# A change to a kernel

A Trainium2 kernel in raw Bass. Each change is traced through the code before it is run; then its result is given, and at the end why.

## The inputs

From the reference program:

~~~python
D_MODEL = 1024
BATCH = 1
SEQ = 1024
DEPTH = 1
CHUNK = 64
N_META = 16
HEAD_DIM = 64
SB_HEADS = 8
SWA_HEADS = 8
SWA_KV_HEADS = 2
SWA_GROUP = SWA_HEADS // SWA_KV_HEADS
SB_WIDTH = SB_HEADS * HEAD_DIM
SWA_WIDTH = SWA_HEADS * HEAD_DIM
SWA_KV_WIDTH = SWA_KV_HEADS * HEAD_DIM
MIX_WIDTH = SB_WIDTH + SWA_WIDTH
IN_WIDTH = 3 * SB_WIDTH + SWA_WIDTH + 2 * SWA_KV_WIDTH
IN_SPLITS = (SB_WIDTH, 2 * SB_WIDTH, 3 * SB_WIDTH, 3 * SB_WIDTH + SWA_WIDTH,
             3 * SB_WIDTH + SWA_WIDTH + SWA_KV_WIDTH)
SB_BLOCK = 128
WINDOW = 128
WINDOW_CHUNKS = WINDOW // CHUNK
ROPE_THETA = 10000.0
PEER_HEADS = 8
PEER_N_KEYS = 128
PEER_N_EXPERTS = PEER_N_KEYS * PEER_N_KEYS
PEER_KEY_DIM = 128
PEER_HALF = PEER_KEY_DIM // 2
PEER_TOPK = 16
PEER_TOKEN_BLOCK = 128
RMS_EPS = 1e-6
kernel_name = 'hybrid_stickbreak_swa_sink_peer_block'
_drawn_inputs = setup_inputs
def setup_inputs(seed: int = 0) -> dict:
    key = jax.random.key(seed)
    ks = jax.random.split(key, 16)
    f32 = jnp.float32
    nrm = lambda k, shape, s: jax.random.normal(k, shape, f32) * s
    return {
        'x': nrm(ks[0], (BATCH, SEQ, D_MODEL), 1.0),
        'meta_tokens': nrm(ks[1], (N_META, D_MODEL), 1.0),
        'ln_mix': 1.0 + nrm(ks[2], (DEPTH, D_MODEL), 0.02),
        'w_in': nrm(ks[3], (DEPTH, D_MODEL, IN_WIDTH), D_MODEL ** -0.5),
        'sb_out_norm': 1.0 + nrm(ks[4], (DEPTH, SB_WIDTH), 0.02),
        'swa_out_norm': 1.0 + nrm(ks[5], (DEPTH, SWA_WIDTH), 0.02),
        'sinks': nrm(ks[6], (DEPTH, SWA_HEADS), 0.5),
        'w_out': nrm(ks[7], (DEPTH, MIX_WIDTH, D_MODEL), MIX_WIDTH ** -0.5),
        'ln_ffn': 1.0 + nrm(ks[8], (DEPTH, D_MODEL), 0.02),
        'peer_query': nrm(ks[9], (DEPTH, D_MODEL, PEER_HEADS * PEER_KEY_DIM), D_MODEL ** -0.5),
        'peer_sub_keys': nrm(ks[10], (DEPTH, PEER_HEADS, 2, PEER_N_KEYS, PEER_HALF), PEER_HALF ** -0.5),
        'expert_u': nrm(ks[11], (DEPTH, PEER_N_EXPERTS, D_MODEL), D_MODEL ** -0.5),
        'expert_v': nrm(ks[12], (DEPTH, PEER_N_EXPERTS, D_MODEL), 0.1),
        'final_norm': 1.0 + nrm(ks[13], (D_MODEL,), 0.02),
    }
def setup_inputs(seed=0):
    import zlib
    import numpy as np
    out = dict(_drawn_inputs(seed))
    spreads = {}
    factors = {'sb_out_norm': 17.387,
     'swa_out_norm': 16.875,
     'sinks': 8.0,
     'ln_ffn': 30.244,
     'final_norm': 7.559}
    for name, (base, spread) in spreads.items():
        noise = np.random.default_rng([zlib.crc32(name.encode()), seed]).standard_normal(out[name].shape)
        drawn = base * np.exp(spread * noise) if base else spread * noise
        out[name] = __import__('jax').numpy.asarray(drawn.astype(out[name].dtype))
    for name, factor in factors.items():
        out[name] = (out[name] * factor).astype(out[name].dtype)
    return out
~~~

## The kernel

This version passes the check below. Parts that the changes do not touch are left out, as marked.

~~~python
from contextlib import ExitStack
import numpy as np
import concourse.bass as bass
from concourse import mybir
F32 = mybir.dt.float32
U32 = mybir.dt.uint32
ALU = mybir.AluOpType
ACT = mybir.ActivationFunctionType
AX = mybir.AxisListType
P = 128
D = 1024
SEQ = 1024
META = 16
HD = 64
HEADS = 8
PAIRS = HEADS // 2
DC = D // P
NT = SEQ // P
L = SEQ + META
QKW = 3 * P
VW = HEADS * HD + P
CHUNK = 64
WIN = META + 3 * CHUNK
PREV = META + CHUNK
KCOLS = META + CHUNK + SEQ
# ... lines 26 to 34 left out
GRP = 2
NG = K // GRP
HALF = P // GRP
# ... lines 38 to 42 left out
    _at += _na * _nb
NC = _at
LEAD, NL = [], 0
for _a0, _na, _nb in ((0, 1, 8), (1, 1, 4), (2, 1, 2), (3, 1, 2), (4, 4, 1)):
# ... lines 47 to 54 stand in the diff
FIRST_AT = 11
LATE = {0: (1, group_units(1, 4)), 1: (2, group_units(2, 2)), 3: (3, group_units(3, 2))}
LATE_OF = (0, 1, 1, 3, 3)
LATE_STEP = {0: (3, 2), 1: (2, 1), 3: (3, 2)}
LATE_AT = {f: [28 + LATE_STEP[f][0] * u // LATE_STEP[f][1] for u in range(len(units))]
           for f, (g, units) in LATE.items()}
LOGS, SOFT, LATER = 2, 4, 4
WEIGHTS = {f: LOGS + (step if each > 1 else 2 * step) for f, (step, each) in LATE_STEP.items()}
Z_BANKS = (2, 4, 5, 3)
ZB = len(Z_BANKS)
LKB = 6
def since(start, each, b, first):
    start += sum(each(LATE_OF[i]) for i in range(first))
    return each(first) * b + (start - each(first) * first)
def unit_base(b, first):
    return since(len(FIRST_UNITS), lambda f: len(LATE[f][1]), b, first)
def add_base(b, first):
    return since(sum(j < NT for _, j in FIRST_UNITS), lambda f: sum(j < NT for _, j in LATE[f][1]), b, first)
def out_base(b, first):
    return since(0, lambda f: LATE[f][1][-1][0] + 1, b, first)
def loads_of(f, m, units=None):
    return sum(1 + (j == NT) for _, j in LATE[f][1][m:units:LKB])
def late_units(first, group):
    return [u for u, at in enumerate(LATE_AT[first]) if at == group]
# ... lines 79 to 82 left out
UNIT_KINDS = [(m, p) for p in range(PAIRS) for m in (QA, KA, VA)] + [(KV, 0), (KV, 1)] + [(QB, p) for p in range(PAIRS)]
# ... lines 84 to 90 left out
NH = NF + 4
SPARE = NF + 11
STB = 4
# ... lines 94 to 103 left out
STREAM_GROUPS = ([0, 1, 2, 4, 6, 7, 8, 9, 12, 21, 23, 33, 35, 37]
# ... lines 105 to 114 left out
    return sum(len(parts) for parts in PARTS[:t]) + i + 1
# ... lines 116 to 127 left out
    BEFORE.append(max((at for at in range(max(0, _G - NB), _G) if SLOT[at] == SLOT[_G]), default=None))
# ... lines 129 to 139 left out
        self.engine, self.semaphore, self.n = engine, semaphore, 0
# ... lines 141 to 149 left out
def block_program(nc, x, meta, w_chunks, w_v, consts, rope_cs, w_out, sinks, ln_ffn, fnorm,
                  w_query, keys_t, experts, out):
    with ExitStack() as ctx:
# ... lines 153 to 158 left out
        def parts(region, sizes):
            at, views = 0, []
# ... lines 161 to 164 left out
        def grid(view, a):
            return view.rearrange("p (a n) -> p a n", a=a)
        ps = ctx.enter_context(nc.psum_tensor("ps", [P, 8, 512], F32))
        cst = sb("cst", C_ALL)
        ident = cst[:, C_ID:C_ID + P]
        negtri = cst[:, C_TRI:C_TRI + P]
        negones = cst[:, C_ONES:C_ONES + P]
# ... lines 172 to 177 left out
        lnmix = cst[:, C_LNM:C_LNM + DC]
        ident64 = cst[:, C_ID64:C_ID64 + HALF]
# ... lines 180 to 186 left out
        xnT = r_uv[:, 2 * D:8 * D].rearrange("p (b c n) -> p b c n", b=SEQ // GW - 1, c=DC)
        xn0_v, vall_v, units_v, xt_v = parts(r_uv[:, 8 * D:], [DC * (GW + META), 3 * VW, 2 * D, 4 * D])
        xn0, vall = grid(xn0_v, DC), grid(vall_v, 3)
# ... lines 190 to 192 left out
        faz_v, fw_v = parts(units_v, [2 * GW * 2, 2 * GW * 2])
        faz, fw = grid(faz_v, 2), grid(fw_v, 2)
        r_wo = sb("r_wo", DC * D)
# ... lines 196 to 202 stand in the diff
        h2cur = sb("h2cur", D)
        wchunk = ([grid(r_wo[:, D * u:D * u + D], DC) for u in range(DC)]
                  + [grid(r_wq[:, D * u:D * u + D], DC) for u in range(5, DC)]
                  + [grid(hnrep[:, u, :], DC) for u in range(2)] + [grid(h2cur[:, :], DC), stream_chunk])
        vprev = sb("vprev", P)
# ... lines 208 to 221 left out
        hnT = grid(sq_v, DC)
# ... lines 223 to 240 left out
        lq = grid(lq_v, 2)
        lkv += parts(sq_v, [2 * P] * (LKB - 2))
        lsp_v, lacc_v, lo_v = parts(ssb_v, [2 * 512, 512, 512])
        lsp, lacc, lo = lsp_v.rearrange("p (u h n) -> p u h n", u=2, h=2), grid(lacc_v, 2), grid(lo_v, 2)
# ... lines 245 to 250 left out
        facc = ssb_v[:, 2 * 512:4 * 512].rearrange("p (u h n) -> p u h n", u=2, h=2)
        fo = grid(qT_v[:, 512:1024], PAIRS)
        q_first, (k_first_v,) = grid(hnn, PAIRS), parts(r_wk[:, TOP_AT:], [PAIRS * (GW + META)])
        k_first = grid(k_first_v, PAIRS)
# ... lines 255 to 281 left out
        lvm_dram = scratch("lvm_dram", [META, PAIRS, P])
        consts_in, side_in, wv_in = sem("consts_in"), sem("side_in"), sem("wv_in")
# ... lines 284 to 287 left out
        v_summed, v_kept, zeroed = sem("v_summed"), sem("v_kept"), sem("zeroed")
        side_out, v_out, kf_out = sem("side_out"), sem("v_out"), sem("kf_out")
# ... lines 290 to 299 left out
        lz_half, lz_ready, llog_ready, lsp_ready, ltri_done, lacc_ready, lw_ready, lw_used = (
            sem("lz_half"), sem("lz_ready"), sem("llog_ready"), sem("lsp_ready"), sem("ltri_done"),
            sem("lacc_ready"), sem("lw_ready"), sem("lw_used"))
# ... lines 303 to 328 left out
        def gate(eng, name, semaphore, value):
            eng.wait_ge(semaphore, value)
            eng.sem_inc(passed[name], 1)
# ... lines 332 to 334 left out
        def _(sp_eng):
# ... lines 336 to 339 left out
            def load_chunk(c):
                m, p, t0, t1 = CHUNKS[c]
                e.dma_start(chunk_home(c), w_chunks[PAIRS * m + p]).then_inc(chunk_in[CHUNK_HOME[c]], 16)
            rope_of = rope_cs.rearrange("p (a n) -> p a n", a=2)
            load_x(0)
            e.dma_start(cst[:, :], consts).then_inc(consts_in, 16)
# ... lines 346 to 350 left out
                load_x(c + 1)
                if c == 4:
                    e.dma_start(cs_of[:, :, :], rope_of[:, :, 0:WIN]).then_inc(tile_in, 16)
# ... lines 354 to 360 stand in the diff
            e.dma_start(lnb[:, :], ln_ffn.partition_broadcast(P)).then_inc(side_in, 16)
            e.dma_start(hs[:, :], x[0:P, :]).then_inc(hs_in, 16)
            e.sem_inc(h2_free, 1)
            def store_piece(i):
# ... lines 365 to 367 left out
                if m == KA and tb == 0:
                    e.dma_start(lkv_dram[:, p, 0:2, 0:P], grid(k_first[:, p, 0:GW], 2)).then_inc(kf_out, 16)
                    e.dma_start(lkm_dram[:, p, :], k_first[:, p, GW:GW + META]).then_inc(kf_out, 16)
                elif m == KV and tb == 0:
                    e.dma_start(kb_dram[:, 0:GW], kb_first).then_inc(kb_out, 16)
                elif m != QA or tb:
                    s = STAGED.index(i)
                    of, out_ = stage[s % STB], stage_out[s % STB]
                    if m == KV and p == 0:
                        e.dma_start(kb_dram[:, t0:t0 + GW], of).then_inc(out_, 16)
                    elif m == KV:
                        e.dma_start(vb_dram[t0:t0 + GW, :].rearrange("(n p) c -> p n c", p=P), grid(of, 2)).then_inc(out_, 16)
                    elif m == QB and tb == 0:
                        e.dma_start(qb_dram[:, 1, p, :], of[:, 0:P]).then_inc(out_, 16)
                    elif m == QB:
                        e.dma_start(qb_dram[:, 2 * tb:2 * tb + 2, p, :], grid(of, 2)).then_inc(out_, 16)
                    elif m == QA:
                        e.dma_start(lq_dram[:, p, t0:t0 + GW], of).then_inc(out_, 16)
                    else:
                        half = P * (m == VA)
                        e.dma_start(lkv_dram[:, p, 2 * tb:2 * tb + 2, half:half + P], grid(of, 2)).then_inc(out_, 16)
            def stored(n):
                for m in range(STB):
                    e.wait_ge(stage_out[m], 16 * sum(i < n for i in STAGED[m::STB]))
            def load_window(t):
                t0 = P * t - CHUNK
                e.dma_start(qb_v, qb_dram[:, t, :, :].rearrange("p i n -> p (i n)")).then_inc(tile_in, 16)
                e.dma_start(kbcur[:, META:WIN], kb_dram[:, t0:t0 + 3 * CHUNK]).then_inc(tile_in, 16)
                e.dma_start(cs_of[:, :, META:WIN], rope_of[:, :, META + P * t:WIN + P * t]).then_inc(tile_in, 16)
                e.dma_start(vprev[META:PREV, :], vb_dram[t0:t0 + CHUNK, :]).then_inc(tile_in, 16)
# ... lines 398 to 402 left out
            for s in range(NS + 1):
# ... lines 404 to 414 left out
                    for c in (4, 5, 6, 7, 0, 1, 2, 3):
                        e.dma_start(wout[:, c, :], w_out[:, c, :]).then_inc(wout_in, 16)
                if s == 13:
# ... lines 418 to 424 stand in the diff
                    e.wait_ge(proj_summed, 11)
                    for c in range(DC):
                        e.dma_start(wq[:, c, :], w_query[:, c, :]).then_inc(wq_in, 16)
                for p in range(PAIRS):
# ... lines 429 to 431 left out
                if s == 21:
# ... lines 433 to 437 left out
                    e.wait_ge(fo_out, 16 * PAIRS)
# ... lines 439 to 450 left out
            def late_moves(b, first):
# ... lines 452 to 469 left out
                at = NG * b + (11 if b else 16)
                for u, (i, j) in enumerate(units):
                    m = u % LKB
                    if u >= 2:
                        piece_moves(at, NG * b + load_group(first, u))
                        at = NG * b + load_group(first, u)
# ... lines 476 to 486 left out
                    else:
                        e.dma_start(grid(lkv[m][:, 0:META], 1), lkm_dram[:, pair_of(i), :]).then_inc(lkv_in[m], 16)
# ... lines 489 to 541 left out
            for h in range(2):
                e.wait_ge(out_ready, NT + h)
                cols = slice(D // 2 * h, D // 2 * h + D // 2)
# ... lines 545 to 547 left out
        def _(pool):
            g = nc.gpsimd
            g.memset(vprev[:, :], 0.0).then_inc(zeroed, 1)
            g.memset(kbcur[:, META:META + CHUNK], 0.0).then_inc(zeroed, 1)
# ... lines 552 to 557 left out
            for u, (p, j) in enumerate(FIRST_UNITS):
                if j < NT:
                    r, c0, own = extent(0, j)
                    gate(pool, "pool", ltri_done, u + 1)
                    add_to(facc[:, p % 2, :, :], lsp[:, u % 2, :, :], c0, own).then_inc(lacc_ready, 1)
            def late_add(b, first, u):
                g_, units = LATE[first]
                i, j = units[u]
                if j < NT:
                    r, c0, own = extent(g_, j)
                    gate(pool, "pool", ltri_done, unit_base(b, first) + u + 1)
# ... lines 569 to 575 stand in the diff
            def add_group(b, late, u):
                at = NG * b + LATE_AT[late][u] + LATER + 4
                return LATE_AT[late][u] + LATER + (3 if NARROW <= at < WIDE else 4)
# ... lines 579 to 605 left out
        def _(act):
# ... lines 607 to 613 left out
            def rsqrt_of(r, sums, n):
                link(a.activation(r, sums, ACT.Ln, scale=1.0 / n, bias=epscol[0:r.shape[0], :]))
                return a.activation(r, r, ACT.Exp, scale=-0.5)
# ... lines 617 to 621 left out
            def square_rows(k):
                n = TILES[k]
                rows = P if n < NT else META
                act.wait_ge(x_in[n], 16)
                link(a.activation(pT_v[0:rows, D * (k % 2):D * (k % 2) + D], xt_of[n][0:rows, :], ACT.Square,
                                  accum_out=nssq[0:rows, k:k + 1]))
                rsqrt_of(nr[0:rows, k:k + 1], nssq[0:rows, k:k + 1], D).then_inc(squared, 1)
            def keep_values(k):
# ... lines 630 to 640 stand in the diff
                    a.activation(own_values, ps[0:rows, 6, 0:P], ACT.Copy).then_inc(v_kept, 1)
            for k in range(5):
                square_rows(k)
            def keep_piece(i):
                m, p, tb, c = PIECES[i]
                scale = QSCALE if m in (QA, QB) else 1.0
                w = GW + META if m == KA and tb == 0 else GW
                sums = piece_sums(i, w)
                if tb == 0 and m in (QA, KA):
                    into = (q_first if m == QA else k_first)[:, p, :]
# ... lines 651 to 658 left out
                if m == QB and tb == 0:
                    a.activation(qb[:, p, :], sums[:, 0:P], ACT.Copy, scale=scale)
                    into, sums = into[:, 0:P], sums[:, P:GW]
                if m == KV and tb == 0:
                    a.activation(kbcur[:, META + CHUNK:WIN], sums[:, 0:P], ACT.Copy)
                    a.activation(kbcur[:, 0:META], piece_sums(i, GW + META)[:, GW:GW + META], ACT.Copy)
                a.activation(into, sums, ACT.Copy, scale=scale).then_inc(proj_kept, 1)
            def unit_logs(u, az, z):
# ... lines 667 to 688 stand in the diff
                if u >= 3:
                    gate(act, "act", ltri_done, ub + u - 2)
                    gate(act, "act", lacc_ready, add_base(b, first) + sum(x < NT for _, x in LATE[first][1][:u - 2]))
                act.wait_ge(lz_ready, ub + u + 1)
                unit_logs(u, lsp3[u % 3][0:r, :, c0:GW], bank(u, r, c0))
            def late_weights(b, first, u):
                ub = unit_base(b, first)
                r, c0, own_ = extent(LATE[first][0], LATE[first][1][u][1])
                if u >= 2:
                    gate(act, "act", lw_used, ub + u - 1)
                act.wait_ge(ltri_done, ub + u + 1)
                a.activation(lw[u % 2][0:r, :, c0:GW], bank(u, r, c0), ACT.Exp).then_inc(lw_ready, 1)
            def tile_step(step, t):
                if step == "exp":
                    act.wait_ge(max_ready, t + 1)
                    for h in range(HEADS):
                        a.activation(ssb[:, h, :], ssb[:, h, :], ACT.Exp, bias=nmx[:, h:h + 1],
                                     accum_out=rs[:, h:h + 1])
                    a.activation(se, se, ACT.Exp).then_inc(exp_ready, 1)
                elif step == "pT":
                    for i in range(2):
                        act.wait_ge(pt_done, 4 * t + i + 1)
                        last = a.activation(pT_of(t)[0][0:PREV, 4 * i:4 * i + 4, :],
                                            grid(ps[0:PREV, 2 + i, :], 4), ACT.Copy)
                    last.then_inc(pt_kept_a, 1)
                elif step == "ob":
                    act.wait_ge(ob_done, t + 1)
                    a.activation(sq[:, 4:8, :], grid(ps[:, 6, :], 4), ACT.Square)
                    a.activation(ob[:, :, :], grid(ps[:, 6, :], 4), ACT.Copy).then_inc(ob_kept, 1)
                elif step == "oa":
                    if t == 0:
                        act.wait_ge(oa_first, PAIRS)
# ... lines 721 to 743 left out
                elif step == "q0":
                    act.wait_ge(qT_done, 1)
                    a.activation(qT[:, 0, :], ps[:, 7, 0:P], ACT.Copy).then_inc(q0_kept, 1)
                elif step == "key0":
                    act.wait_ge(key0_read, 1)
                    a.activation(s_all[:, 0, :], ps[:, 1, 0:P], ACT.Copy)
                    a.activation(s_all[:, PH, :], ps[:, 7, 0:P], ACT.Copy).then_inc(key0_kept, 1)
# ... lines 751 to 762 left out
                elif step[0] == "gexp":
                    h0, h1 = PARTS[t][step[1]]
                    act.wait_ge(gate_in, part_number(t, step[1]))
                    a.activation(gn[:, TOPK * h0:TOPK * h1], gn[:, TOPK * h0:TOPK * h1], ACT.Exp).then_inc(gate_exp, 1)
            at0 = {9: ["exp", ("V", 0)], 10: ["pT"], 11: [("V", 1)], 13: [("V", 2)], 14: ["ob"], 16: ["ob_r2"], 19: ["oa", "r2"],
                   20: ["h2sq"], 22: ["hnT"], 23: ["q0", "key0"], 25: [("gexp", 0)]}
            for s in range(NS + 1):
# ... lines 770 to 793 left out
                if FIRST_AT <= s < FIRST_AT + DC:
                    c = (4, 5, 6, 7, 0, 1, 2, 3)[s - FIRST_AT]
                    if s == FIRST_AT:
                        act.wait_ge(wout_in, 16 * DC)
# ... lines 798 to 800 left out
            at = {5: "exp", 8: "pT", 10: "ob", 11: "oa", 13: "r2", 16: "h2sq", 19: "hnT", 24: ("qT", 0),
# ... lines 802 to 840 left out
        def _(dve):
# ... lines 842 to 863 left out
            def keep_turned(k):
                n = TILES[k]
                rows = P if n < NT else META
                if n < 2 or n == NT:
                    at = P * n if n < NT else GW
                    into = xn0[:, :, at:at + rows]
# ... lines 870 to 872 left out
                for c in range(0, DC, 4):
# ... lines 874 to 886 left out
            def softplus(u, sp, az, z, c0, own_):
                i = v.scalar_tensor_tensor(out=sp[:, :, c0:GW], in0=z, scalar=0.0, in1=az, op0=ALU.max, op1=ALU.add)
                if own_:
                    link(i)
# ... lines 891 to 898 stand in the diff
                if u >= 2:
# ... lines 900 to 906 stand in the diff
                v.tensor_copy(fo[:, p, :], ps[:, 7, base + P:base + GW]).then_inc(oa_first, 1)
            def late_softplus(b, first, u):
                g, units = LATE[first]
                r, c0, own_ = extent(g, units[u][1])
                sp = lsp3[u % 3][0:r, :, :]
                dve.wait_ge(llog_ready, unit_base(b, first) + u + 1)
                softplus(u, sp, sp[:, :, c0:GW], bank(u, r, c0), c0, own_)
            def late_out(b, first, i):
                if i >= 2:
                    dve.wait_ge(lo_out[i % 2], 8 * (out_base(b, first) + i - i % 2))
                dve.wait_ge(lw_used, unit_base(b, first) + last_of(first, i) + 1)
                v.tensor_copy(lo[:, i % 2, :], ps[:, 6, GW * (i % 2):GW * (i % 2) + GW]).then_inc(lo_ready, 1)
            def spread(into, of, n0, n1):
                for q in range(GRP):
                    for j in range(GRP):
                        last = v.tensor_copy(
                            into[HALF * q:HALF * q + HALF, n0:n1].rearrange("p (m j) -> p m j", j=GRP)[:, :, j],
                            of[HALF * j:HALF * j + HALF, n0:n1].rearrange("p (m q) -> p m q", q=GRP)[:, :, q])
                return last
            def repeat_rows():
                for q in range(GRP):
                    for j in range(GRP):
                        last = v.tensor_copy(hnrep[HALF * q:HALF * q + HALF, j, :], hnn[HALF * j:HALF * j + HALF, :])
# ... lines 930 to 972 left out
            def tile_step(step, t):
                if step == "rope":
                    k0 = META if t else 0
# ... lines 976 to 1107 left out
            at = {2: "rope", 4: "mask", 6: "norm", 8: "pT", 14: "r2", 15: "h2", 17: "hn", 33: ("scores", 0), 34: ("numbers", 0),
# ... lines 1109 to 1128 left out
            for s in range(max(at0) + 1):
                c = s - FIRST_AT
                if c in (4, 8):
                    dve.wait_ge(lw_used, len(FIRST_UNITS) * c // 8)
# ... lines 1133 to 1137 left out
                if s in at0:
                    if at0[s] == ("open", 0):
                        dve.wait_ge(kf_out, 16 * 2 * PAIRS)
# ... lines 1141 to 1215 left out
        def _(pe):
            t_ = nc.tensor
            pe.sem_inc(rows_used, NB)
            pe.wait_ge(consts_in, 16)
            def idle_products(n):
                for _ in range(n):
                    t_.matmul(ps[:, 7, 0:P], ident, ident, start=True, stop=True)
            def turn_rows(k):
                n = TILES[k]
                rows = P if n < NT else META
# ... lines 1226 to 1228 left out
                for c in range(DC):
                    last = t_.transpose(ps[:, 2 + 2 * (k % 2) + c // 4, P * (c % 4):P * (c % 4) + rows],
                                        xt_of[n][0:rows, P * c:P * c + P], ident[0:rows, 0:rows])
                last.then_inc(turned, 1)
            def sum_values(k):
                at, rows = ((0, P), (P, P), (GW, META))[k]
                if k == 0:
                    pe.wait_ge(wv_in, 16)
                    pe.wait_ge(rope_done, 1)
                else:
# ... lines 1239 to 1252 stand in the diff
                if CHUNK_START[c] == i:
                    gate(pe, "pe", chunk_in[CHUNK_HOME[c]], 16 * chunk_loads(c))
                if i in (0, 4, NF):
# ... lines 1256 to 1264 left out
                if i >= NH:
                    at = STREAM_GROUPS[i - NH]
# ... lines 1267 to 1269 left out
                    for b in range(STREAM_BLOCKS):
                        if after <= NG * b + SSQ_AT[b] < at:
                            gate(pe, "pe", h2_ready, b + 2)
                        if after <= NG * b + KEYS_AT < at:
                            gate(pe, "pe", key_kept, 4 * b + 8)
                w = chunk_home(c)
                if m == VA or (m, p) == (KV, 1):
                    for u in range(2):
                        for c in range(DC):
                            last = t_.matmul(piece_sums(i)[:, P * u:P * u + P], xnT[:, tb - 1, c, P * u:P * u + P],
                                             w[:, c, :], start=c == 0, stop=c == DC - 1)
                else:
                    width = GW + META if tb == 0 and m in (KA, KV) else GW
                    for c in range(DC):
# ... lines 1284 to 1295 stand in the diff
                                 stop=not own and rest == GW, skip_group_check=True)
                if own:
                    last = t_.matmul(bank(u, r, c0, rest), ident, maskneg.unsqueeze(1).to_broadcast([P, 2, P]),
                                     start=False, stop=rest == GW, skip_group_check=True)
                if rest < GW:
                    last = t_.matmul(bank(u, r, rest), negones[:, 0:r], acc[:, :, rest:GW], start=False, stop=True,
                                     skip_group_check=True)
                last.then_inc(ltri_done, 1)
            def unit_weigh(out, c0, r, values, w, start, stop):
                for h in range(2):
# ... lines 1306 to 1315 stand in the diff
                    if u == 0:
                        gate(pe, "pe", pt_kept_a, 1)
                        gate(pe, "pe", pt_kept_v, 1)
# ... lines 1319 to 1325 stand in the diff
                gate(pe, "pe", lsp_ready, u + 1)
# ... lines 1327 to 1332 stand in the diff
                if u == len(FIRST_UNITS) // 2:
                    gate(pe, "pe", oa_first, 2)
# ... lines 1335 to 1342 stand in the diff
                r, c0, own = extent(g, j)
                ub = unit_base(b, first)
                m = u % LKB
                if h == 0:
                    if u < ZB:
# ... lines 1348 to 1353 left out
                    before = sum(loads_of(LATE_OF[k], m) for k in range(first)) - each * first
                    gate(pe, "pe", lkv_in[m], 16 * each * b + 16 * (before + loads_of(first, m, u + 1)))
                    if u >= ZB:
# ... lines 1357 to 1363 stand in the diff
                r, c0, own = extent(g, j)
                gate(pe, "pe", lsp_ready, unit_base(b, first) + u + 1)
                if c0 + own < GW:
                    gate(pe, "pe", lacc_ready, add_base(b, first) + sum(x < NT for _, x in units[:u]))
                unit_later(u, r, c0, own, lsp3[u % 3], lacc)
            def late_weigh(b, first, u):
# ... lines 1370 to 1374 left out
                gate(pe, "pe", lw_ready, unit_base(b, first) + u + 1)
                unit_weigh(ps[:, 6, GW * (i % 2):GW * (i % 2) + GW], c0, r, lkv[u % LKB][:, P:2 * P], lw[u % 2],
                           j == 2 * g + 1, j == NT)
            def tile_step(step, t):
                if step == "turn":
                    k0 = META if t else 0
                    if t == 0:
                        pe.wait_ge(zeroed, 2)
                        pe.wait_ge(proj_kept, 1 + PAIRS)
# ... lines 1384 to 1391 left out
                    t_.matmul(ps[:, 2 if t else 7, k0:WIN], perm, kbcur[:, k0:WIN], start=True, stop=True)
                    t_.matmul(ps[:, 6, :], perm, qb_v, start=True, stop=True).then_inc(turn_done, 1)
# ... lines 1394 to 1411 left out
                elif step == "pv":
                    pe.wait_ge(pt_kept_a, t + 1)
                    pe.wait_ge(pt_kept_v, t + 1)
                    if t == 0:
                        pe.wait_ge(v_kept, 3)
# ... lines 1417 to 1437 left out
                elif step[0] == "mix":
                    i = step[1]
                    c0, c1 = step[2:] or (0, 4)
                    pe.wait_ge(wout_scaled, 1 if i >= 2 else 2 if c1 == 2 else 3)
# ... lines 1442 to 1466 left out
                elif step[0] == "query":
                    h = step[1]
                    if h == 0:
                        pe.wait_ge(wq_in, 16 * DC)
                    c0, c1 = step[2:] or (0, DC)
# ... lines 1472 to 1479 left out
                elif step == "key0":
                    pe.wait_ge(q0_kept, 1)
                    pe.wait_ge(proj_kept, NF + 3)
                    for i in range(2):
                        rows = slice(HD * i, HD * i + HD)
                        last = t_.matmul(ps[:, (1, 7)[i], 0:P], qT[rows, 0, :], keysT[rows, 0, :], start=True, stop=True)
                    last.then_inc(key0_done, 1)
                elif step[0] == "keys":
# ... lines 1488 to 1490 left out
                    for i, bank in KEY_PARTS[step[1]]:
                        rows = slice(HD * (i // 2), HD * (i // 2) + HD)
                        if bank == 7 and t == 0:
                            gate(pe, "pe", key0_kept, 1)
                        for h in range(1 if t == 0 and step[1] == 0 else 0, 4):
                            last = t_.matmul(ps[:, bank, P * h:P * h + P], qT[rows, 4 * (i % 2) + h, :],
                                             keysT[rows, 4 * (i % 2) + h, :], start=True, stop=True)
                        last.then_inc(key_done, 1)
            at0 = {7: ["turn"], 8: ["scores"], 9: [("V", 0)], 10: ["pT"], 11: [("V", 1)], 13: [("V", 2)], 14: ["pv"],
                   15: ["ob_sum", ("mix", 2)], 16: [("mix", 3)], 18: [("mix", 0, 0, 2), ("mix", 1, 0, 2)],
                   19: ["ssq", ("mix", 0, 2, 4), ("mix", 1, 2, 4)], 22: ["hnT"],
                   23: [("query", 0), ("query", 1, 0, 2), "key0", ("query", 1, 2, DC), ("query", 2), ("query", 3), ("query", 4), ("keys", 0)],
# ... lines 1503 to 1506 left out
            idle_products(6)
            for s in range(NS + 1):
                c = s - FIRST_AT
# ... lines 1510 to 1522 stand in the diff
                    if step[0] == "V":
                        sum_values(step[1])
                    else:
# ... lines 1526 to 1530 left out
            at = {1: ["turn"], 3: ["scores"], 7: ["pT"], 9: ["pv"], 10: [("mix", 0)], 11: [("mix", 1)], 12: ["ssq", ("mix", 2)],
                  13: [("mix", 3)], 18: ["hnT"], 29: [("keys", 1)]}
            at.update({20 + h: [("query", h)] for h in range(PH)})
            at[25].append(("keys", 0))
# ... lines 1535 to 1571 left out
def constants():
# ... lines 1573 to 1586 left out
    c[:, C_WM:C_WM + WIN] = np.where(seen & (part != 1), 0, NEG)
    c[:, C_WM + WIN:C_WM + 2 * WIN] = np.where(seen, 0, NEG)
    return c
def rope_table():
    f = np.float32
    half = HD // 2
    freq = f(10000.0) ** (-np.arange(half, dtype=f) / f(half))
    position = np.concatenate([np.arange(META), np.zeros(CHUNK), np.arange(META, L)]).astype(f)
    angle = (position[None, :] * np.tile(freq, P // half)[:, None]).astype(f)
    sign = np.where(np.arange(P) % HD < half, f(-1), f(1))[:, None]
    return np.concatenate([np.cos(angle), sign * np.sin(angle)], axis=1).astype(f)
def kernel(x, meta_tokens, ln_mix, w_in, sb_out_norm, swa_out_norm, sinks, w_out, ln_ffn, peer_query,
# ... lines 1599 to 1601 left out
    def rows(w):
        return w.reshape(-1, P, w.shape[-1]).transpose(1, 0, 2)
    w_in, w_out = np.asarray(w_in)[0], np.asarray(w_out)[0]
    width = HEADS * HD
    order = np.arange(width).reshape(2, PAIRS, HD).transpose(1, 0, 2).reshape(-1)
    qa, ka, va, qb, kb, vb = np.split(w_in, [width, 2 * width, 3 * width, 4 * width, 4 * width + P], axis=1)
    qb = qb[:, order]
    w_chunks = np.stack([rows(m[:, P * i:P * i + P]) for m in (qa, ka, qb, va) for i in range(PAIRS)] + [rows(kb), rows(vb)])
    w_out = np.concatenate([w_out[:width], w_out[width:][order]])
    gains = np.concatenate([np.asarray(sb_out_norm)[0], np.asarray(swa_out_norm)[0][order]])
    consts = constants()
    consts[:, C_GAIN:C_GAIN + 8] = gains.reshape(8, P).T
    consts[:, C_LNM:C_LNM + DC] = np.asarray(ln_mix)[0].reshape(DC, P).T
# ... lines 1615 to 1621 stand in the diff
        ("experts", np.concatenate([np.asarray(expert_u)[0], np.asarray(expert_v)[0]], axis=1)),
    ]
    nc = bacc.Bacc("TRN2", target_bir_lowering=False, num_devices=1, dynamic_dma_scratch_size=4096)
    arrays, args = {}, []
    for name, array in given:
        arrays["in_" + name] = np.ascontiguousarray(array)
# ... lines 1628 to 1632 left out
~~~

## The check

Each version is built for the chip and then run in the instruction-level simulator with its race detector on. The run must end, and the outputs must be finite and agree with the reference within bounds. A version can fail by a data race, a semaphore race, a deadlock, NaN or inf, wrong values, a read of memory that it has not written, or a refusal by the build. The simulator fills memory that was never written with NaN and refuses most reads of bytes that still belong to an earlier tile.

## Change 1, to the kernel above

~~~diff
--- before.py
+++ after.py
@@ -47,8 +47,11 @@
     LEAD.append((_a0, _na, _nb, NL))
     NL += _na * _nb
 GW = 2 * P
+FAR = P // PAIRS
 def group_units(g, pairs):
     return [(i, j) for i in range(pairs) for j in list(range(2 * g + 1, -1, -1)) + [NT]]
+def meta_rows(p):
+    return slice(FAR * p, FAR * p + META)
 def extent(g, j):
     return (P if j < NT else META), (P if j == 2 * g + 1 else 0), (P if 2 * g <= j < NT else 0)
 FIRST_UNITS = [(p, j) for c in (0, 2) for j in (1, 0, NT) for p in (c, c + 1)]
@@ -196,7 +199,7 @@
         wout = grid(r_wo[:, :], DC)
         r_wq = sb("r_wq", DC * D)
         wq = grid(r_wq[:, :], DC)
-        wv = grid(r_wq[:, 0:DC * VW], DC)
+        wv = r_wq[:, 0:DC * VW].rearrange("p (c i n) -> p c i n", c=DC, i=PAIRS)
         stream_chunk = grid(sb("stream_chunk", D)[:, :], DC)
         hnrep_v = sb("hnrep", GRP * D)
         hnrep = grid(hnrep_v[:, :], GRP)
@@ -354,7 +357,7 @@
             load_chunk(7)
             e.dma_start(sinkb[:, :], sinks.partition_broadcast(P)).then_inc(side_in, 16)
             load_chunk(8)
-            e.dma_start(wv[:, :, :], w_v).then_inc(wv_in, 16)
+            e.dma_start(grid(r_wq[:, 0:DC * VW], DC), w_v).then_inc(wv_in, 16)
             for c in range(9, NF + 2):
                 load_chunk(c)
             e.dma_start(keysT[:, :, :], keys_t).then_inc(side_in, 16)
@@ -418,7 +421,8 @@
                     e.wait_ge(v_kept, 3)
                     for p in range(PAIRS):
                         e.dma_start(lkv_dram[:, p, 0:2, P:2 * P], vall[:, 0:2, P * p:P * p + P]).then_inc(v_out, 16)
-                    e.dma_start(lvm_dram[:, :, :].rearrange("m i n -> m (i n)"), vall[0:META, 2, 0:512]).then_inc(v_out, 16)
+                    for p in range(PAIRS):
+                        e.dma_start(lvm_dram[:, p, :], vall[meta_rows(p), 2, 0:P]).then_inc(v_out, 16)
                     e.dma_start(vb_dram[0:P, :], vown[:, :]).then_inc(side_out, 16)
                     e.dma_start(vb_dram[P:2 * P, :], vall[:, 1, 512:VW]).then_inc(side_out, 16)
                     e.wait_ge(v_summed, 3)
@@ -569,7 +573,7 @@
                     add_to(lacc, lsp3[u % 3], c0, own).then_inc(lacc_ready, 1)
             gate(pool, "pool", turned, NT + 1)
             gate(pool, "pool", side_out, 16 * 2)
-            gate(pool, "pool", v_out, 16 * 5)
+            gate(pool, "pool", v_out, 16 * 2 * PAIRS)
             gate(pool, "pool", v_summed, 3)
             gate(pool, "pool", proj_summed, NF)
             gate(pool, "pool", lw_used, len(FIRST_UNITS))
@@ -630,11 +634,12 @@
                 n, rows = ((0, P), (1, P), (2, META))[k]
                 act.wait_ge(v_summed, k + 1)
                 if k == 2:
-                    far, cut = ps[HALF:HALF + META, 6, :], VW // 2
-                    a.activation(vall[0:META, 2, 0:cut], ps[0:META, 6, 0:cut], ACT.Copy)
-                    a.activation(vall[0:META, 2, cut:512], far[:, 0:512 - cut], ACT.Copy)
                     act.wait_ge(zeroed, 2)
-                    a.activation(vprev[0:META, :], far[:, 512 - cut:VW - cut], ACT.Copy).then_inc(v_kept, 1)
+                    for p in range(PAIRS):
+                        a.activation(vall[meta_rows(p), 2, 0:P], ps[meta_rows(p), 6, 0:P], ACT.Copy)
+                    for p in range(PAIRS):
+                        last = a.activation(vprev[0:META, FAR * p:FAR * p + FAR], ps[meta_rows(p), 6, P:P + FAR], ACT.Copy)
+                    last.then_inc(v_kept, 1)
                 else:
                     a.activation(vall[0:rows, n, 0:512], ps[0:rows, 7, :], ACT.Copy)
                     own_values = (vown[:, :], vall[:, 1, 512:VW])[k]
@@ -667,22 +672,24 @@
                 link(a.activation(az, z, ACT.Abs))
                 link(a.activation(az, az, ACT.Exp, scale=-1.0))
                 a.activation(az, az, ACT.Ln, bias=1.0).then_inc(llog_ready, 1)
-            def bank(u, r, c0):
-                return grid(ps[0:r, Z_BANKS[u % ZB], :], 2)[:, :, c0:GW]
+            def bank(u, r, c0, r0=0):
+                return grid(ps[r0:r0 + r, Z_BANKS[u % ZB], :], 2)[:, :, c0:GW]
             def first_logs(u):
                 p, j = FIRST_UNITS[u]
                 r, c0, own_ = extent(0, j)
                 if u >= 2:
                     gate(act, "act", lsp_ready, u - 1)
                 act.wait_ge(lz_ready, u + 1)
-                unit_logs(u, grid(faz[0:r, u % 2, :], 2)[:, :, c0:GW], bank(u, r, c0))
+                r0 = FAR * p * (j == NT)
+                unit_logs(u, grid(faz[r0:r0 + r, u % 2, :], 2)[:, :, c0:GW], bank(u, r, c0, r0))
             def first_weights(u):
                 p, j = FIRST_UNITS[u]
                 r, c0, own_ = extent(0, j)
                 if u >= 2:
                     gate(act, "act", lw_used, u - 1)
                 act.wait_ge(ltri_done, u + 1)
-                a.activation(grid(fw[0:r, u % 2, :], 2)[:, :, c0:GW], bank(u, r, c0), ACT.Exp).then_inc(lw_ready, 1)
+                r0 = FAR * p * (j == NT)
+                a.activation(grid(fw[r0:r0 + r, u % 2, :], 2)[:, :, c0:GW], bank(u, r, c0, r0), ACT.Exp).then_inc(lw_ready, 1)
             def late_logs(b, first, u):
                 ub = unit_base(b, first)
                 r, c0, own_ = extent(LATE[first][0], LATE[first][1][u][1])
@@ -891,8 +898,8 @@
                     i = v.tensor_tensor(sp[:, :, c0:c0 + P], sp[:, :, c0:c0 + P],
                                         mask01.unsqueeze(1).to_broadcast([P, 2, P]), ALU.mult)
                 i.then_inc(lsp_ready, 1)
-            def bank(u, r, c0):
-                return grid(ps[0:r, Z_BANKS[u % ZB], :], 2)[:, :, c0:GW]
+            def bank(u, r, c0, r0=0):
+                return grid(ps[r0:r0 + r, Z_BANKS[u % ZB], :], 2)[:, :, c0:GW]
             def first_softplus(u):
                 p, j = FIRST_UNITS[u]
                 r, c0, own_ = extent(0, j)
@@ -900,7 +907,9 @@
                     gate(dve, "dve", ltri_done, u - 1)
                     gate(dve, "dve", lacc_ready, sum(x < NT for _, x in FIRST_UNITS[:u - 1]))
                 dve.wait_ge(llog_ready, u + 1)
-                softplus(u, lsp[0:r, u % 2, :, :], grid(faz[0:r, u % 2, :], 2)[:, :, c0:GW], bank(u, r, c0), c0, own_)
+                r0 = FAR * p * (j == NT)
+                softplus(u, lsp[r0:r0 + r, u % 2, :, :], grid(faz[r0:r0 + r, u % 2, :], 2)[:, :, c0:GW],
+                         bank(u, r, c0, r0), c0, own_)
             def first_out(p):
                 base = GW * (p % 2)
                 v.tensor_copy(oa[:, p, :], ps[:, 7, base:base + P])
@@ -1239,14 +1248,14 @@
                     pe.wait_ge(v_kept, k)
                 if k == 2:
                     for c in range(DC):
-                        for i in range(2):
-                            last = t_.matmul(ps[HALF * i:HALF * i + META, 6, 0:VW // 2], xn0[:, c, at:at + META],
-                                             wv[:, c, VW // 2 * i:VW // 2 * i + VW // 2], start=c == 0, stop=c == DC - 1)
+                        for i in range(PAIRS):
+                            last = t_.matmul(ps[meta_rows(i), 6, 0:VW // PAIRS], xn0[:, c, at:at + META],
+                                             wv[:, c, i, :], start=c == 0, stop=c == DC - 1)
                 else:
-                    for bank, c0, w in ((7, 0, 512), (6, 512, P)):
+                    for bank, c0, w in ((7, 0, P), (6, P, FAR)):
                         for c in range(DC):
-                            last = t_.matmul(ps[0:rows, bank, 0:w], xn0[:, c, at:at + rows], wv[:, c, c0:c0 + w],
-                                             start=c == 0, stop=c == DC - 1)
+                            last = t_.matmul(grid(ps[0:rows, bank, 0:PAIRS * w], PAIRS), xn0[:, c, at:at + rows],
+                                             wv[:, c, :, c0:c0 + w], start=c == 0, stop=c == DC - 1)
                 last.then_inc(v_summed, 1)
             def sum_piece(i):
                 m, p, tb, c = PIECES[i]
@@ -1284,12 +1293,12 @@
                         tokens = xnT[:, tb - 1, c, :] if tb else xn0[:, c, 0:width]
                         last = t_.matmul(piece_sums(i, width), w[:, c, :], tokens, start=c == 0, stop=c == DC - 1)
                 last.then_inc(proj_summed, 1)
-            def bank(u, r, c0, c1=GW):
-                return grid(ps[0:r, Z_BANKS[u % ZB], :], 2)[:, :, c0:c1]
-            def unit_scores(u, h, r, c0, k, q):
+            def bank(u, r, c0, c1=GW, r0=0):
+                return grid(ps[r0:r0 + r, Z_BANKS[u % ZB], :], 2)[:, :, c0:c1]
+            def unit_scores(u, h, opens, r, c0, k, q, r0=0):
                 rows = slice(HD * h, HD * h + HD)
-                t_.matmul(bank(u, r, c0)[:, h, :], k[rows, 0:r], q[rows, c0:GW], start=h == 0, stop=False,
-                          skip_group_check=True).then_inc((lz_half, lz_ready)[h], 1)
+                t_.matmul(bank(u, r, c0, r0=r0)[:, h, :], k[rows, 0:r], q[rows, c0:GW], start=opens, stop=False,
+                          skip_group_check=True).then_inc(lz_half if opens else lz_ready, 1)
             def unit_later(u, r, c0, own, sp, acc):
                 rest = c0 + own
                 last = t_.matmul(bank(u, r, c0), negtri[0:r, 0:r], sp[0:r, :, c0:GW], start=False,
@@ -1306,10 +1315,10 @@
                     last = t_.matmul(out[HD * h:HD * h + HD, c0:GW], values[0:r, HD * h:HD * h + HD], w[0:r, h, c0:GW],
                                      start=start, stop=stop, skip_group_check=True)
                 last.then_inc(lw_used, 1)
-            def first_scores(u, h):
+            def first_scores(u, h, opens):
                 p, j = FIRST_UNITS[u]
                 r, c0, own = extent(0, j)
-                if h == 0:
+                if opens:
                     gate(pe, "pe", proj_kept, K_PIECE[p] + 1)
                     if u >= ZB:
                         gate(pe, "pe", lw_ready, u - ZB + 1)
@@ -1319,7 +1328,7 @@
                 else:
                     gate(pe, "pe", lz_half, u + 1)
                 k0 = P * j if j < NT else GW
-                unit_scores(u, h, r, c0, k_first[:, p, k0:k0 + r], q_first[:, p, :])
+                unit_scores(u, h, opens, r, c0, k_first[:, p, k0:k0 + r], q_first[:, p, :], FAR * p * (j == NT))
             def first_later(u):
                 p, j = FIRST_UNITS[u]
                 r, c0, own = extent(0, j)
@@ -1327,6 +1336,17 @@
                 if c0 + own < GW:
                     gate(pe, "pe", lacc_ready, sum(x < NT for _, x in FIRST_UNITS[:u - 1]))
                 unit_later(u, r, c0, own, lsp[:, u % 2, :, :], facc[:, p % 2, :, :])
+            def first_later_metas(u):
+                gate(pe, "pe", lsp_ready, u + 2)
+                gate(pe, "pe", lacc_ready, sum(x < NT for _, x in FIRST_UNITS[:u]))
+                for v in (u, u + 1):
+                    p = FIRST_UNITS[v][0]
+                    t_.matmul(bank(v, META, 0, r0=FAR * p), negtri[meta_rows(p), meta_rows(p)],
+                              lsp[meta_rows(p), v % 2, :, :], start=False, stop=False, skip_group_check=True)
+                for v in (u, u + 1):
+                    p = FIRST_UNITS[v][0]
+                    t_.matmul(bank(v, META, 0, r0=FAR * p), negones[:, 0:META], facc[:, p % 2, :, :], start=False, stop=True,
+                              skip_group_check=True).then_inc(ltri_done, 1)
             def first_weigh(u):
                 p, j = FIRST_UNITS[u]
                 r, c0, own = extent(0, j)
@@ -1335,8 +1355,11 @@
                 gate(pe, "pe", lw_ready, u + 1)
                 if u in (0, 4):
                     gate(pe, "pe", v_kept, 2 if u == 0 else 3)
-                unit_weigh(ps[:, 7, GW * (p % 2):GW * (p % 2) + GW], c0, r, vall[:, min(j, 2), P * p:P * p + P],
-                           grid(fw[:, u % 2, :], 2), j == 1 and p % 2 == 0, j == NT)
+                out_ = ps[:, 7, GW * (p % 2):GW * (p % 2) + GW]
+                if j == NT:
+                    unit_weigh(out_, c0, r, vall[meta_rows(p), 2, 0:P], grid(fw[meta_rows(p), u % 2, :], 2), False, True)
+                else:
+                    unit_weigh(out_, c0, r, vall[:, j, P * p:P * p + P], grid(fw[:, u % 2, :], 2), j == 1 and p % 2 == 0, False)
             def late_scores(b, first, u, h):
                 g, units = LATE[first]
                 i, j = units[u]
@@ -1357,7 +1380,7 @@
                         gate(pe, "pe", lw_ready, ub + u - ZB + 1)
                 else:
                     gate(pe, "pe", lz_half, ub + u + 1)
-                unit_scores(u, h, r, c0, lkv[m], lq[:, i % 2, :])
+                unit_scores(u, h, h == 0, r, c0, lkv[m], lq[:, i % 2, :])
             def late_later(b, first, u):
                 g, units = LATE[first]
                 i, j = units[u]
@@ -1510,13 +1533,16 @@
                 for u in (2 * c - 4, 2 * c - 3):
                     if 0 <= u < len(FIRST_UNITS):
                         first_weigh(u)
-                for u in (2 * c - 2, 2 * c - 1):
-                    if 0 <= u < len(FIRST_UNITS):
-                        first_later(u)
-                for h in range(2):
-                    for u in (2 * c, 2 * c + 1):
-                        if 0 <= u < len(FIRST_UNITS):
-                            first_scores(u, h)
+                if 0 < c <= len(FIRST_UNITS) // 2:
+                    if FIRST_UNITS[2 * c - 2][1] == NT:
+                        first_later_metas(2 * c - 2)
+                    else:
+                        first_later(2 * c - 2)
+                        first_later(2 * c - 1)
+                if 0 <= c < len(FIRST_UNITS) // 2:
+                    for opens in (True, False):
+                        first_scores(2 * c, 0 if opens else 1, opens)
+                        first_scores(2 * c + 1, 1 if opens else 0, opens)
                 if s == 8:
                     pe.wait_ge(side_in, 16 * N_SIDE)
                 for step in at0.get(s, ()):
@@ -1615,7 +1641,7 @@
     keys_t = np.asarray(peer_sub_keys)[0].transpose(1, 3, 0, 2).reshape(P, PH, NKEYS)
     given = [
         ("x", np.asarray(x)[0]), ("meta", np.asarray(meta_tokens)), ("w_chunks", w_chunks),
-        ("w_v", rows(np.concatenate([va, vb], axis=1))), ("consts", consts),
+        ("w_v", rows(np.concatenate([m[:, w * i:w * i + w] for i in range(PAIRS) for m, w in ((va, P), (vb, FAR))], axis=1))), ("consts", consts),
         ("rope_cs", rope_table()), ("w_out", rows(w_out)), ("sinks", np.asarray(sinks)[0]),
         ("ln_ffn", np.asarray(ln_ffn)[0]), ("fnorm", np.asarray(final_norm)),
         ("w_query", rows(np.asarray(peer_query)[0])), ("keys_t", keys_t),
~~~

### Trace

1. The hunks in order.
- `FAR = P // PAIRS` = 32; `meta_rows(p)` = rows 32p to 32p+16.
- `wv` becomes a view [128, 8, 4, w] over r_wq[:, 0:8*640], so w = 160.
- The load of `w_v` uses the old 3-D view of the same bytes.
- `lvm_dram` is stored by four DMAs instead of one, each [16, 128], `v_out` +16 each.
- Pool waits `v_out` for 16*8 instead of 16*5.
- ACT `keep_values` k = 2: eight copies from bank 6, row groups 0, 32, 64, 96.
- ACT and DVE `bank` gain `r0`; the first units' meta logs, weights and softplus move to rows 32p.
- PE `sum_values`: four column tiles for k = 2; strided moving operands for k = 0, 1.
- PE `unit_scores` gets `opens` and `r0`; new `first_later_metas`; `first_weigh` takes meta rows; the step loop reorders h for the odd unit.
- Host: `w_v` is interleaved per pair as (va 128, vb 32).

2. Weights layout. The host concatenates, for i in 0..3, va[:, w*i:w*i+w] with w = 128 and vb with w = 32. The generator's inner iteration binds m and w, so the slices follow (va,128), (vb,32). Total 4*160 = 640 columns, equal to VW = 512+128. The w_v array stays [128, 8, 640], matching the load view. `wv[:, c, i, :]` is 160 wide and `VW // PAIRS` = 160. In a list comprehension inside `kernel`, `PAIRS`, `P`, `FAR` are module globals. This is consistent.

3. `sum_values` k = 0, 1. Bank 7: `(7, 0, P)` gives out grid(ps[0:128, 7, 0:512], 4), shape [128, 4, 128], moving [128, 4, 128] with step 160. Out column 128i+n is va column 128i+n. Bank 6: w = 32, out [128, 4, 32], moving columns 128 to 160: vb column 32i+n. The ACT copies ps[0:rows, 7, :] and ps[0:rows, 6, 0:128] remain right. Sizes are 512 and 128 columns, within one bank.

4. `sum_values` k = 2. Out rows 32i..32i+16, bank 6, columns 0:160. lhsT = xn0[:, c, 256:272], K = 128, M = 16, column tile at 32i. Does interleaving four accumulation groups in one bank clear one another's bits? The Trainium skill's PSUM page puts the zero region at bank × quadrants written, so each start clears only its own quadrant. Start at c = 0 for each i, then c = 1..7 accumulate. Sound. Output start partition 96 with 16 rows is legal, since column tiles are at 0/32/64/96. All four are full-K row tiles, so different-row-tile collision does not arise. Does PE wait for bank 6 to be read? `pe.wait_ge(v_kept, k)` gives v_kept 2, after ACT read k = 1 from bank 6.

5. ACT k = 2. Copies ps[meta_rows(p), 6, 0:128] into vall[meta_rows(p), 2, 0:128], same partitions. Then vprev[0:16, 32p:32p+32] from ps[meta_rows(p), 6, 128:160], input start 32p and output start 0: a cross-quadrant move on ACT. The old code moved far rows (64) to 0 too. `act.wait_ge(zeroed, 2)` precedes the vprev write. Only the last copy increments `v_kept`; ACT is one in-order queue, and an increment on the last of a series stands after all of them, as ACT is strict FIFO. The vall copies moved after the zeroed wait; zeroed comes from Pool's first instructions, so no cycle. vprev columns 32p.. hold vb columns 32p.. for the metas: correct.

6. vall index 2 now has only rows 32p..+16, columns 0:128. Readers: `lvm_dram[:, p, :]` from vall[meta_rows(p), 2, 0:P], written for each p. Shape [16, 128] each. `e.wait_ge(v_kept, 3)` stands before. `first_weigh` reads vall[meta_rows(p), 2, 0:P]. v_out per run: four + four = 8 DMAs, 128 = 16*2*PAIRS. Are there other waiters on `v_out`? Lines 452 to 469 are left out; a visible wait there cannot be read. A wait for 80 would be a weaker wait for late moves; the only printed wait was changed. The omitted line may exist, and does not decide anything from here.

7. First-unit order. FIRST_UNITS: c = 0: (0,1),(1,1),(0,0),(1,0),(0,16?)... NT = 8, so u4 = (0,8), u5 = (1,8); c = 2: u6 = (2,1), u7 = (3,1), u8 = (2,0), u9 = (3,0), u10 = (2,8), u11 = (3,8). Length 12, so `len // 2` = 6 steps. Banks: Z_BANKS (2,4,5,3)[u % 4]. u4 bank 2, u5 bank 4, u10 bank 5, u11 bank 3.

8. Scores order. For each c: opens True: first_scores(2c, 0, True), first_scores(2c+1, 1, True); then first_scores(2c, 1, False), first_scores(2c+1, 0, False). In `unit_scores`, start = opens. The first matmul in the bank × quadrants clears bits; the second, other h columns, overwrites where clear. For (u odd) h = 1 writes columns 256+c0.. first, then h = 0. Same bank, separate columns. lz_half increments on opens, lz_ready on the other. Does the h order pair different row tiles into one bank? h selects K rows 64h, row tiles 0 and 64. In a bank, the two matmuls of one unit use different row tiles, so they need ordering: `gate(pe, "pe", lz_half, u + 1)` in the non-opening branch. For u = 2c it waits lz_half ≥ 2c+1, and 2c+2 for the odd unit. lz_half increments in order u, u+1 by PE in-order completions; so lz_half ≥ 2c+1 means the 2c opener is done. Between the second opener (u odd, h = 1, bank B') and first non-opener (u even, h = 1, bank B): same row tile, different banks. Closed.

9. Do the metas' opening gates hold? `if u >= ZB: lw_ready u-ZB+1`: bank 2's previous unit u0 was read by ACT for weights. For u4, the quadrant is 0; u5 writes bank 4, quadrant 1 (rows 32..48); DVE's and ACT's reads of u1 precede lw_ready 2. After u5, u9 uses bank 4 all rows, K rows 64h, M = 128, start clears all four quadrants. Fine.

10. `unit_scores` for metas: bank(u, 16, 0, r0=32p)[:, h, :], lhsT k[rows, 0:16] with K = 64, M = 16. Row tile at 64h, column tile at 32p. K = 64 rows with a 32-column tile: a 64×32 tile at (64h, 32p). The skill requires the row from operand start and column from output start; both at permitted starts. In the old code it was 64×32 at column 0, and the late path keeps that. Column 96 with 16 columns is on the same rule.

11. Meta logs. ACT: faz[32p.., u%2, :] and bank rows 32p: same start. Metas only at r = 16, c0 = 0. DVE softplus: `sp` = lsp[r0:r0+r, u % 2], in0 bank (PSUM), in1 faz at the same rows. Quadrants match; at most one PSUM input. The softplus body uses sp[:, :, ...] without absolute rows in the printed lines. Own is 0 for NT, so the mask path is skipped.

12. `first_later_metas(u)`, u = 4. Waits lsp_ready 6, lacc_ready sum over FIRST_UNITS[:4] = 4; u = 10: lsp_ready 12, lacc_ready counts j<NT in the first 10 = 8. Both facc slots are needed, so [:u] covers u1's and u0's second adds. Matmuls: lhsT negtri[meta_rows(p), meta_rows(p)], a diagonal 16×16 block of the 128 triangle; the block depends on k−n only, so it equals the corner block. rhs lsp[meta_rows(p), v%2, :, :], K = 16 rows at 32p: row tile 32p, column tile 32p. p = 0: u4 bank 2; p = 1: bank 4. The operands both start at 32p.

13. Then the negones matmul for v: lhsT negones[:, 0:16], K = 128, into bank(v), adding facc of all 128 rows. Is there a row-tile conflict within one bank? First v = 4 with a 32-row tile at row 0, then v = 5 at row 32 in another bank, then K = 128 into v = 4's bank. Different row tilings in the same bank × quadrant; the page names different row tiles of one tiling mode colliding. The K = 128 product includes every row group, so it shares row group 0 or 32 with the earlier one and passes through the same array rows; the old `unit_later` did K = 16 then K = 128 directly adjacent. The ordering is at least as spaced now.

14. Is the scores matmul of h = 1 still in flight against K = 16 at row 32p in one bank? lsp_ready ≥ u+2 follows ACT's lz_ready wait, so those matmuls have completed.

15. Semaphore ltri_done. In metas it increments for v = u then u+1: order preserved. ACT `first_weights(u)` waits ltri_done u+1. But the first K=16 matmuls have no increments; in-order completion covers them. Facc reuse: Pool's next add, u6 at p = 2, slot 0: `gate ltri_done u+1` = 7; the open of the accumulation there happens after u4's read, ltri_done ≥ 5. DVE's lsp slot reuse waits ltri_done u-1: for u6, ≥ 5; u4's tri matmul preceded its increment. Fine. Does the initial own add (copy) reach facc columns before the metas read? u0 (j=1) has c0 = 128; u2 (j=0) c0 = 0, own = 128. Unchanged.

16. Deadlock test of `first_later_metas`: it waits lsp_ready 6 before any ltri_done 5. DVE softplus of u5 waits ltri_done ≥ 4 and lacc_ready for FIRST_UNITS[:4] = 4; Pool's adds for u2, u3 need ltri_done 3, 4. ACT logs u5 wait lsp_ready 4. None need ltri_done 5. For u = 10: DVE u11 waits ltri_done 10, lacc_ready 8. ACT order: logs against weights in the left-out step loop; weights of u2, u3 need no `ltri_done` above 4. Closed as printed.

17. `first_weigh` metas: lhsT vall[meta_rows(p), 2, 64h:64h+64], rhs fw[meta_rows(p), u%2][0:16, h, :], K = 16 at row tile 32p, out rows 64h, bank 7, columns 256(p%2). Here the possible collision: u4 (p=0, row tile 0) then u5 (p=1, row tile 32) both write bank 7, quadrants 0..1 for h = 0. Order: u4 h0 (rows 0..63), u4 h1 (64..127), u5 h0 (rows 0..63, other columns), u5 h1. The two TensorE writes from different row tiles into one bank × quadrant need a wait.

18. Is there one? `first_weigh(5)` waits lw_ready 6, and the lines between are partly shown: `gate(pe, "pe", lw_ready, u + 1)`, with u = 4's check for v_kept only. lw_ready 6 comes from ACT's weights of u5, which wait ltri_done 6, not lw_used of u4. ACT may have finished both weights before PE reaches u4's weigh, so nothing printed separates u4's matmuls from u5's. Lines 1325-1332 region's hidden gate at `if u == len(FIRST_UNITS) // 2` is for u = 6 only. Do the four in question overlap? K = 16 at row 0 against K = 16 at row 32: different row groups, concurrently running, one bank. The skill's PSUM page says different row tiles must not access one bank at once and that software must synchronise. The previous version kept all metas at row 0, the same row tile.

19. The same question for K = 128 u3 before u4: it covers row group 0. And u10 (row 64), u11 (row 96) repeat the hazard in bank 7. The two-line tail of `first_weigh` just before lw_ready is unprinted (one unchanged line in the diff between `extent` and the lw_ready gate), and it was the `oa_first` gate at u == 6 as shown in the kernel. So no wait on lw_used by PE appears.

20. The author took care with the same rule in `first_scores`, where lz_half gates the row-tile pair, which indicates that the check enforces it. For `first_later_metas` the tri matmuls at rows 0 and 32 go to banks 2 and 4, and at rows 64 and 96 to banks 5 and 3, so they are free of it. For `sum_values` row tiles are full.

21. Weighing. Values, layouts, counts and waits agree. The unordered pair is u4/u5 (and u10/u11) in `first_weigh`, row tiles 0 and 32 into bank 7 quadrants without a semaphore between. It occurs in every schedule where `lw_ready` is already 6, and no printed line orders it. The forecast is a PSUM bank conflict, met before any value comparison; the remaining doubt is whether the checker models row-tile overlap between two in-order TensorE writes.

Verdict before the run: it fails with a data race (chance of passing: 36 in 100).

### Result

The version failed with a data race.

~~~text
PsumBankConflict: PSUM bank conflict (core 0): PE WRITE(ps) and the earlier PE WRITE(ps) both use PSUM bank 7, partitions 0-31, and nothing orders them: the earlier instruction is PE instruction #334 and engine PE is only synchronized with PE instructions through #319. PSUM collision: two Tensor Engine matmuls from different row tiles (stationary operands at SBUF partitions 0 and 32, tiling mode 32x64) write the same PSUM bank quadrant (partitions 0-63 and 0-63) without ordering. The PE array runs different row tiles of one tiling mode concurrently; on trn2 this is NRT error 1004 (PSUM_COLLISION) at 4 or more fp32 columns per matmul and silently wrong sums at 1-2 columns.
Prior Instruction I-18131 :  PE Matmult out=[dt.float32@ps_set+3584:[[4096, 64], [1, 256]]] in=[dt.float32@r_uv_set+13312:[[18432, 16], [1, 256]], dt.float32@r_uv_set+11648:[[18432, 16], [1, 64]]] start_tensor_calc=False stop_tensor_calc=True tile_size=(32, 64) tile_position=(0, 0) 
Current Instruction I-18135 :  PE Matmult out=[dt.float32@ps_set+3840:[[4096, 64], [1, 256]]] in=[dt.float32@r_uv_set+603648:[[18432, 16], [1, 256]], dt.float32@r_uv_set+601472:[[18432, 16], [1, 64]]] start_tensor_calc=False stop_tensor_calc=True tile_size=(32, 64) tile_position=(32, 0) 
~~~

## Trying a fix

Steps 17 to 19 found it: u = 4 has its row tile at partition 0 and u = 5 at partition 32, and both write bank 7, partitions 0-63. A wait for `lw_used` at `u` must separate them; u = 10 and u = 11 need the same.

~~~diff
--- before.py
+++ after.py
@@ -1358,4 +1358,6 @@
                 out_ = ps[:, 7, GW * (p % 2):GW * (p % 2) + GW]
                 if j == NT:
+                    if u % 2:
+                        gate(pe, "pe", lw_used, u)
                     unit_weigh(out_, c0, r, vall[meta_rows(p), 2, 0:P], grid(fw[meta_rows(p), u % 2, :], 2), False, True)
                 else:
~~~

Units 0 to u - 1 each raise `lw_used` once, earlier in the same queue, so the gate at 5 or 11 can be met and places the odd meta unit after its partner. Unit 10 is already ordered after unit 5: `lw_ready` 11 follows ACT's gate on `lw_used` 9. No count that the printed waits use moves. What remains is a fault hidden behind this one, such as a left-out wait for `v_out`, or a count kept on `passed`. Chance of passing: 84 in 100.

The patched version passed the check.

The pass confirms that the waits for `lw_used` at 5 and at 11 can be met and that the pairs of meta units are ordered; the patched version was not run on a chip. It is a completion wait, so it cures the fault. The feared left-out `v_out` wait and a count kept on `passed` caused no failure in the simulator.

## Why change 1 failed

The rule is on the Trainium skill's PSUM page: TensorE writes from different row tiles of one tiling mode must not meet in one bank and quadrant, and software has to order them, since issue order does not. Before change 1 both meta units of a pair took values and weights from row 0, one row tile, so queue order was enough. A chip would be harmed (not run): at 256 columns per matmul the skill gives error 1004.

The trace in hindsight. Steps 17 and 18 decided it. Step 19 is false in "is unprinted": both lines, `if u == len(FIRST_UNITS) // 2:` and `gate(pe, "pe", oa_first, 2)`, are printed; step 18 likewise calls that gate "hidden". Step 7 writes "(0,16?)", where unit 4 is (0, 8), and gives 8 itself. Step 12's "u1's and u0's second adds" are the adds of units 2 and 3, the second ones of pairs 0 and 1; units 0 and 1 add once each.

Steps 6, 12 and 16 lean on left-out lines: other `v_out` waits, the `negtri` constants, ACT's step loop. The patched version's pass settles those for the simulator, as well as the K = 128 neighbours in steps 13 and 19. Step 21's doubt whether the checker models in-order TensorE writes is settled: it does.

To carry over. When a change moves matmul operands to different SBUF start partitions below full K, list the TensorE writes into the same PSUM bank quadrant from different row tiles of one tiling mode, adjacent or not, and check that a wait, on the earlier write's completion or on something that itself follows that completion, or an explicit drain after the earlier write, stands before the later write.
